# Layer-boundary phase: uneven token chunks, separate schedule tables for the last chunk, squares buffer moved into the weight slab, prefetch moved later

A Trainium2 kernel in raw Bass, reviewed for correctness before it was run.

## The reference

~~~python
import jax, jax.numpy as jnp
from jax import lax
import numpy as np
D_MODEL = 1024
BATCH = 1
SEQ = 128
DEPTH = 4
DEC_BATCH = 1
DEC_SEQ = 1024
PAST_LEN = 128
GRID_W = 64
N_MIXERS = 3
D_INNER = D_MODEL
RMS_EPS = 1e-6
RWKV_HEAD = 64
RWKV_HEADS = D_INNER // RWKV_HEAD
DECAY_LORA = 64
ICL_LORA = 64
GN_EPS = 64e-5
HEAD_DIM = 64
N_HEADS = D_INNER // HEAD_DIM
KV_HEADS = 4
Q_PER_KV = N_HEADS // KV_HEADS
ROPE_FREQS = HEAD_DIM // 4
ROPE_BASE = 10000.0
Q_BLOCK = 128
ATTN_IN_COLS = (N_HEADS + 2 * KV_HEADS) * HEAD_DIM + D_INNER
CONV_W = 3
N_LAYERS_A = (DEPTH + 2) // 3
N_LAYERS_B = (DEPTH + 1) // 3
N_LAYERS_C = DEPTH // 3
kernel_name = 'hybrid_rwkv7_gqa_shortconv_diffusion_step'
def rmsnorm(x, w):
    x32 = x.astype(jnp.float32)
    y = x32 * lax.rsqrt(jnp.mean(x32 * x32, axis=-1, keepdims=True) + RMS_EPS)
    return (y * w.astype(jnp.float32)).astype(x.dtype)
def neighbours(x):
    z = jnp.zeros_like(x[:, :1])
    prev = jnp.concatenate([z, x[:, :-1]], axis=1)
    nxt = jnp.concatenate([x[:, 1:], z], axis=1)
    return prev, nxt
def axial_rope_tables(rows):
    row = jnp.repeat(jnp.arange(rows), GRID_W)
    col = jnp.tile(jnp.arange(GRID_W), rows)
    inv = ROPE_BASE ** (-jnp.arange(ROPE_FREQS, dtype=jnp.float32) / ROPE_FREQS)
    ang = jnp.stack([row, col], axis=-1).astype(jnp.float32)[:, :, None] * inv
    return jnp.cos(ang), jnp.sin(ang)
def rope2d(x, cos, sin):
    xa = x.astype(jnp.float32).reshape(x.shape[:-1] + (2, 2, ROPE_FREQS))
    x1, x2 = xa[..., 0, :], xa[..., 1, :]
    c, s = cos[:, None], sin[:, None]
    out = jnp.stack([x1 * c - x2 * s, x2 * c + x1 * s], axis=-2)
    return out.reshape(x.shape).astype(x.dtype)
def block_attention(q, k, v):
    b, s = q.shape[:2]
    nb = s // Q_BLOCK
    qb = q.reshape(b, nb, Q_BLOCK, KV_HEADS, Q_PER_KV, HEAD_DIM).swapaxes(0, 1)
    scale = HEAD_DIM ** -0.5
    def one_block(qi):
        sc = jnp.einsum('bqkgd,btkd->bkgqt', qi, k).astype(jnp.float32) * scale
        pr = jax.nn.softmax(sc, axis=-1).astype(v.dtype)
        return jnp.einsum('bkgqt,btkd->bqkgd', pr, v)
    o = lax.map(one_block, qb)
    return o.swapaxes(0, 1).reshape(b, s, N_HEADS * HEAD_DIM)
def bidir_delta_scan(r, w, k, v, kk, a, s0):
    def orient(t):
        return jnp.concatenate([t[:, :, :1], jnp.flip(t[:, :, 1:], axis=1)], axis=2)
    xs = tuple(jnp.moveaxis(orient(t), 1, 0) for t in (r, w, k, v, kk, a))
    def step(S, inp):
        r_t, w_t, k_t, v_t, kk_t, a_t = inp
        sa = jnp.einsum('bdhvk,bdhk->bdhv', S, -kk_t)
        S = (S * w_t[..., None, :] + sa[..., None] * (kk_t * a_t)[..., None, :]
             + v_t[..., None] * k_t[..., None, :])
        return S, jnp.einsum('bdhvk,bdhk->bdhv', S, r_t)
    s_final, ys = lax.scan(step, s0, xs)
    return orient(jnp.moveaxis(ys, 0, 1)), s_final
def rwkv_mixer(h, p, j, s0):
    b, s, _ = h.shape
    prev, nxt = neighbours(h)
    xx = 0.5 * (prev + nxt) - h
    xs = h[:, :, None, :] + xx[:, :, None, :] * p['rwkv_mu'][j]
    rkvg = jnp.einsum('bsmd,mde->bsme', xs[:, :, :4], p['rwkv_w_in'][j])
    r, k, v, g = rkvg[:, :, 0], rkvg[:, :, 1], rkvg[:, :, 2], rkvg[:, :, 3]
    xw, xa = xs[:, :, 4], xs[:, :, 5]
    lw = p['rwkv_decay0'][j] + jnp.einsum(
        'bszr,zre->bsze', jnp.tanh(jnp.einsum('bsd,zdr->bszr', xw, p['rwkv_decay1'][j])), p['rwkv_decay2'][j])
    decay = jnp.exp(-jnp.exp(-jax.nn.softplus(-lw.astype(jnp.float32)) - 0.5))
    icl = jax.nn.sigmoid((p['rwkv_icl0'][j] + jnp.einsum(
        'bszr,zre->bsze', jnp.einsum('bsd,zdr->bszr', xa, p['rwkv_icl1'][j]), p['rwkv_icl2'][j])).astype(jnp.float32))
    def heads(t):
        return t.reshape(t.shape[:-1] + (RWKV_HEADS, RWKV_HEAD)).astype(jnp.float32)
    kk = heads(k * p['rwkv_k_k'][j])
    kk = kk / jnp.maximum(jnp.sqrt(jnp.sum(kk * kk, axis=-1, keepdims=True)), 1e-12)
    k_dir = k[:, :, None].astype(jnp.float32) * (1.0 + (icl - 1.0) * p['rwkv_k_a'][j].astype(jnp.float32))
    r_h, v_h, k_h, w_h, a_h = heads(r), heads(v), heads(k_dir), heads(decay), heads(icl)
    def two(t):
        return jnp.broadcast_to(t[:, :, None], (b, s, 2) + t.shape[2:])
    y, s_final = bidir_delta_scan(two(r_h), w_h, k_h, two(v_h), two(kk), a_h, s0)
    y = y.sum(axis=2)
    mu = jnp.mean(y, axis=-1, keepdims=True)
    var = jnp.mean(jnp.square(y - mu), axis=-1, keepdims=True)
    y = ((y - mu) * lax.rsqrt(var + GN_EPS)).reshape(b, s, D_INNER)
    y = y * p['rwkv_gn_w'][j].astype(jnp.float32) + p['rwkv_gn_b'][j].astype(jnp.float32)
    bonus = (jnp.sum(r_h[:, :, None] * k_h * p['rwkv_r_k'][j].astype(jnp.float32), axis=-1, keepdims=True)
             * v_h[:, :, None]).sum(axis=2).reshape(b, s, D_INNER)
    out = ((y + bonus) * jax.nn.silu(g.astype(jnp.float32))).astype(h.dtype)
    return out @ p['rwkv_w_out'][j], s_final.astype(h.dtype)
def attn_qkvg(h, p, j):
    b, s, _ = h.shape
    nq, nk = N_HEADS * HEAD_DIM, KV_HEADS * HEAD_DIM
    proj = h @ p['attn_w_in'][j]
    q = rmsnorm(proj[..., :nq].reshape(b, s, N_HEADS, HEAD_DIM), p['attn_q_norm'][j])
    k = rmsnorm(proj[..., nq:nq + nk].reshape(b, s, KV_HEADS, HEAD_DIM), p['attn_k_norm'][j])
    v = proj[..., nq + nk:nq + 2 * nk].reshape(b, s, KV_HEADS, HEAD_DIM)
    g = proj[..., nq + 2 * nk:]
    return q, k, v, g
def attn_context(h, p, j):
    q, k, v, g = attn_qkvg(h, p, j)
    o = block_attention(q, k, v)
    return (o * jax.nn.silu(g)) @ p['attn_w_out'][j], (k, v)
def attn_latent(h, p, j, k_ctx, v_ctx, cos, sin):
    q, k, v, g = attn_qkvg(h, p, j)
    q, k = rope2d(q, cos, sin), rope2d(k, cos, sin)
    k_all = jnp.concatenate([k, k_ctx.astype(k.dtype)], axis=1)
    v_all = jnp.concatenate([v, v_ctx.astype(v.dtype)], axis=1)
    o = block_attention(q, k_all, v_all)
    return (o * jax.nn.silu(g)) @ p['attn_w_out'][j]
def conv_mixer(h, p, j):
    proj = h @ p['conv_w_in'][j]
    bg, cg, u, g = jnp.split(proj, 4, axis=-1)
    u = cg * u
    prev, nxt = neighbours(u)
    w = p['conv_w'][j]
    u = prev * w[0] + u * w[1] + nxt * w[2] + p['conv_b'][j]
    return (bg * u * jax.nn.silu(g)) @ p['conv_w_out'][j]
def sublayer(x, cond, p, i, mixer_fn):
    ada = jax.nn.silu(cond) @ p['w_ada'][i] + p['b_ada'][i]
    shift, scale, gate = jnp.split(ada[:, None, :], 3, axis=-1)
    h = rmsnorm(x, p['norm_pre'][i]) * (1.0 + scale) + shift
    m, extra = mixer_fn(h)
    return x + gate * rmsnorm(m, p['norm_post'][i]), extra
def setup_inputs(seed: int = 0) -> dict:
    key = jax.random.key(seed)
    ks = iter(jax.random.split(key, 64))
    D, E = D_MODEL, D_INNER
    def nrm(shape, scale):
        return jax.random.normal(next(ks), shape, jnp.float32) * scale
    def uni(shape):
        return jax.random.uniform(next(ks), shape, jnp.float32)
    return {
        'x_prompt': nrm((BATCH, SEQ, D), 1.0),
        'x_sample': nrm((DEC_BATCH, DEC_SEQ, D), 1.0),
        'state_rwkv': nrm((DEC_BATCH, N_LAYERS_A, 2, RWKV_HEADS, RWKV_HEAD, RWKV_HEAD), 0.3),
        'cache_k': nrm((DEC_BATCH, N_LAYERS_B, PAST_LEN, KV_HEADS, HEAD_DIM), 1.0),
        'cache_v': nrm((DEC_BATCH, N_LAYERS_B, PAST_LEN, KV_HEADS, HEAD_DIM), 1.0),
        'c': nrm((DEC_BATCH, D), 1.0),
        'c_ctx': nrm((D,), 1.0),
        'norm_pre': 1.0 + nrm((DEPTH, D), 0.02),
        'norm_post': 1.0 + nrm((DEPTH, D), 0.02),
        'w_ada': nrm((DEPTH, D, 3 * D), 0.5 * D ** -0.5),
        'b_ada': nrm((DEPTH, 3 * D), 0.02),
        'rwkv_mu': uni((N_LAYERS_A, 6, D)),
        'rwkv_w_in': nrm((N_LAYERS_A, 4, D, E), D ** -0.5),
        'rwkv_decay0': nrm((N_LAYERS_A, 2, E), 0.5),
        'rwkv_decay1': nrm((N_LAYERS_A, 2, D, DECAY_LORA), D ** -0.5),
        'rwkv_decay2': nrm((N_LAYERS_A, 2, DECAY_LORA, E), 0.3 * DECAY_LORA ** -0.5),
        'rwkv_icl0': nrm((N_LAYERS_A, 2, E), 0.5),
        'rwkv_icl1': nrm((N_LAYERS_A, 2, D, ICL_LORA), D ** -0.5),
        'rwkv_icl2': nrm((N_LAYERS_A, 2, ICL_LORA, E), 0.3 * ICL_LORA ** -0.5),
        'rwkv_k_k': 0.85 + nrm((N_LAYERS_A, E), 0.02),
        'rwkv_k_a': 1.0 + nrm((N_LAYERS_A, E), 0.02),
        'rwkv_r_k': nrm((N_LAYERS_A, RWKV_HEADS, RWKV_HEAD), 0.1),
        'rwkv_gn_w': 1.0 + nrm((N_LAYERS_A, E), 0.02),
        'rwkv_gn_b': nrm((N_LAYERS_A, E), 0.02),
        'rwkv_w_out': nrm((N_LAYERS_A, E, D), E ** -0.5),
        'attn_w_in': nrm((N_LAYERS_B, D, ATTN_IN_COLS), D ** -0.5),
        'attn_q_norm': 1.0 + nrm((N_LAYERS_B, HEAD_DIM), 0.02),
        'attn_k_norm': 1.0 + nrm((N_LAYERS_B, HEAD_DIM), 0.02),
        'attn_w_out': nrm((N_LAYERS_B, E, D), E ** -0.5),
        'conv_w_in': nrm((N_LAYERS_C, D, 4 * E), D ** -0.5),
        'conv_w': nrm((N_LAYERS_C, CONV_W, E), CONV_W ** -0.5),
        'conv_b': nrm((N_LAYERS_C, E), 0.02),
        'conv_w_out': nrm((N_LAYERS_C, E, D), E ** -0.5),
    }
def reference(x_prompt, x_sample, state_rwkv, cache_k, cache_v, c, c_ctx,
              norm_pre, norm_post, w_ada, b_ada,
              rwkv_mu, rwkv_w_in, rwkv_decay0, rwkv_decay1, rwkv_decay2,
              rwkv_icl0, rwkv_icl1, rwkv_icl2, rwkv_k_k, rwkv_k_a, rwkv_r_k,
              rwkv_gn_w, rwkv_gn_b, rwkv_w_out,
              attn_w_in, attn_q_norm, attn_k_norm, attn_w_out,
              conv_w_in, conv_w, conv_b, conv_w_out):
    p = dict(norm_pre=norm_pre, norm_post=norm_post, w_ada=w_ada, b_ada=b_ada,
             rwkv_mu=rwkv_mu, rwkv_w_in=rwkv_w_in, rwkv_decay0=rwkv_decay0,
             rwkv_decay1=rwkv_decay1, rwkv_decay2=rwkv_decay2, rwkv_icl0=rwkv_icl0,
             rwkv_icl1=rwkv_icl1, rwkv_icl2=rwkv_icl2, rwkv_k_k=rwkv_k_k, rwkv_k_a=rwkv_k_a,
             rwkv_r_k=rwkv_r_k, rwkv_gn_w=rwkv_gn_w, rwkv_gn_b=rwkv_gn_b, rwkv_w_out=rwkv_w_out,
             attn_w_in=attn_w_in, attn_q_norm=attn_q_norm, attn_k_norm=attn_k_norm,
             attn_w_out=attn_w_out, conv_w_in=conv_w_in, conv_w=conv_w, conv_b=conv_b,
             conv_w_out=conv_w_out)
    x = x_prompt
    cond_ctx = c_ctx[None, :]
    new_s, new_k, new_v = [], [], []
    for i in range(DEPTH):
        j, kind = i // N_MIXERS, i % N_MIXERS
        if kind == 0:
            s0 = jnp.zeros((x.shape[0], 2, RWKV_HEADS, RWKV_HEAD, RWKV_HEAD), jnp.float32)
            x, st = sublayer(x, cond_ctx, p, i, lambda h: rwkv_mixer(h, p, j, s0))
            new_s.append(st)
        elif kind == 1:
            x, kv = sublayer(x, cond_ctx, p, i, lambda h: attn_context(h, p, j))
            new_k.append(kv[0])
            new_v.append(kv[1])
        else:
            x, _ = sublayer(x, cond_ctx, p, i, lambda h: (conv_mixer(h, p, j), None))
    y_prompt = x
    rows = x_sample.shape[1] // GRID_W
    cos, sin = axial_rope_tables(rows)
    x = x_sample
    for i in range(DEPTH):
        j, kind = i // N_MIXERS, i % N_MIXERS
        if kind == 0:
            s0 = state_rwkv[:, j].astype(jnp.float32)
            x, _ = sublayer(x, c, p, i, lambda h: rwkv_mixer(h, p, j, s0))
        elif kind == 1:
            x, _ = sublayer(x, c, p, i, lambda h: (attn_latent(h, p, j, cache_k[:, j], cache_v[:, j], cos, sin), None))
        else:
            x, _ = sublayer(x, c, p, i, lambda h: (conv_mixer(h, p, j), None))
    y_sample = x
    return (y_prompt, y_sample, jnp.stack(new_s, axis=1), jnp.stack(new_k, axis=1), jnp.stack(new_v, axis=1))
_drawn_inputs = setup_inputs
def setup_inputs(seed=0):
    import zlib
    import numpy as np
    out = dict(_drawn_inputs(seed))
    spreads = {}
    factors = {'state_rwkv': 5.022,
     'cache_k': 3.099,
     'norm_post': 4.363,
     'rwkv_k_k': 5.922,
     'rwkv_gn_w': 6.891,
     'rwkv_gn_b': 6.189,
     'attn_q_norm': 8.0,
     'attn_k_norm': 2.685,
     'conv_b': 8.0}
    for name, (base, spread) in spreads.items():
        noise = np.random.default_rng([zlib.crc32(name.encode()), seed]).standard_normal(out[name].shape)
        drawn = base * np.exp(spread * noise) if base else spread * noise
        out[name] = __import__('jax').numpy.asarray(drawn.astype(out[name].dtype))
    for name, factor in factors.items():
        out[name] = (out[name] * factor).astype(out[name].dtype)
    return out
~~~

## The kernel before

This version passed the check below.

Parts that the change does not touch are left out, as marked.

~~~python
from contextlib import ExitStack
import math
import numpy as np
import concourse.bass as bass
from concourse import mybir
from concourse.alu_op_type import AluOpType as ALU
ACT = mybir.ActivationFunctionType
F32 = mybir.dt.float32
F32R = mybir.dt.float32r
P = 128
D = 1024
NB = D // P
CTX = 128
LAT = 1024
T = CTX + LAT
NT = T // P
NLT = LAT // P
CH = 3
CW = T // CH
HD = 64
RMS_EPS = 1e-6
GN_EPS = 64e-5
DECAY_SCALE = math.exp(-0.5)
WSLOTS = 2
MIXER = (0, 1, 2, 0)
A_SW0, A_A0, A_R, A_K, A_KK, A_V, A_SW1, A_A1 = range(8)
R_SW, R_A, R_R, R_K, R_KK, R_V = range(6)
class Core:
    pass
def build(nc, io, layers=(0, 1, 2, 3)):
    g = Core()
    g.io = io
    dram = lambda name, shape: nc.dram_tensor(name, shape, F32, kind="Internal").ap()
# ... lines 34 to 38 left out
    with ctx:
        sb = lambda name, shape: ctx.enter_context(nc.sbuf_tensor(name, shape, F32))
# ... lines 41 to 44 left out
        g.x, g.x_r = sb_both("x_resid", [P, NB, T])
        g.slab, g.slab_r = sb_both("w_slab", [P, WSLOTS, NB * P])
        arena_at = -(-nc.sbuf_base // 32) * 32
        g.arena = sb("arena", [P, 4 * NB * T])
        g.big_r = [nc.alloc_sbuf_tensor_at(f"big_r{i}", [P, NB, T], F32R, offset=arena_at + 4 * i * NB * T) for i in range(4)]
        g.w_out = {}
# ... lines 51 to 62 left out
        g.ps = ctx.enter_context(nc.psum_tensor("ps", [P, 8, 512], F32))
        n = NB * T
        g.big = [g.arena[:, i * n:(i + 1) * n].rearrange("p (b t) -> p b t", b=NB) for i in range(4)]
        phase_start(nc, g)
        phase_prenorm(nc, g, layers[0])
        for layer in layers:
            j = layer // 3
            if MIXER[layer] == 0:
                phase_rwkv_project(nc, g, layer, j)
                phase_scan(nc, g, j)
                phase_rwkv_finish(nc, g, j)
            elif MIXER[layer] == 1:
                phase_attention_project(nc, g)
                phase_attention(nc, g)
            else:
                phase_conv(nc, g)
            phase_boundary(nc, g, layer, layer == layers[-1])
CHAN = {}
def chan_layout():
# ... lines 82 to 98 left out
class Sems:
# ... lines 100 to 107 left out
    def __call__(self, *names):
        got = [self.nc.alloc_semaphore(f"{n}_{Sems.phases}") for n in names]
        self.taken += got
        return got[0] if len(got) == 1 else got
ADA_TILES = 4
ADA_GROUPS = 24 // ADA_TILES
def phase_start(nc, g):
    io = g.io
    c = chan_layout()
    with ExitStack() as ctx:
# ... lines 118 to 120 left out
        SLOTS = 2 * ADA_TILES
        wa_in = [sem(f"wa_in{i}") for i in range(2)]
        wsz = NB * 512
        wa = [g.arena[:, i * wsz:(i + 1) * wsz].rearrange("p (k n) -> p k n", k=NB) for i in range(SLOTS)]
        at = SLOTS * wsz
        rows = [g.arena[:, at + i * 512:at + (i + 1) * 512] for i in range(2)]
        at += 1024
        cond = g.arena[:, at:at + 16].rearrange("p (k c) -> p k c", c=2)
        sig = g.arena[:, at + 16:at + 32].rearrange("p (k c) -> p k c", c=2)
        silu = g.arena[:, at + 32:at + 48].rearrange("p (k c) -> p k c", c=2)
        ada = g.ada[:, :, :, :].rearrange("p l n c -> p (l n) c")
        block = ctx.enter_context(nc.Block())
# ... lines 133 to 186 left out
        def _(dve):
# ... lines 188 to 204 left out
            k = 0
            for layer in range(4):
                a = g.ada[:, layer]
                n0 = c["norm_pre"] + 8 * layer
                pre = g.chan[:, n0:n0 + 8].rearrange("p (n o) -> p n o", o=1).to_broadcast([P, 8, 2])
                n1 = c["norm_post"] + 8 * layer
                post = g.chan[:, n1:n1 + 8].rearrange("p (n o) -> p n o", o=1).to_broadcast([P, 8, 2])
                nc.vector.scalar_tensor_tensor(a[:, 8:16, :], a[:, 8:16, :], 1.0, pre, op0=ALU.add, op1=ALU.mult).then_inc(vec_ok, 1)
# ... lines 213 to 217 left out
def norm_matmuls(pe, g, sq, sq_ok, used, banks):
    for b in range(NB):
# ... lines 220 to 223 left out
        mm.then_inc(used, 1)
def phase_prenorm(nc, g, layer):
    h = g.big[0]
    tmp = g.big[1]
    sq = [g.big[2][:, i, :] for i in range(2)]
    ms, root, rstd = g.big[2][:, 2, :], g.big[2][:, 3, :], g.big[2][:, 4, :]
    ada = g.ada[:, layer]
    with ExitStack() as ctx:
        sem = Sems(nc, ctx)
        sq_ok, sq_used, ms_ok, root_ok, rstd_ok, tmp_ok, h_ok, x_st, next_in = sem(
            "sq_ok", "sq_used", "ms_ok", "root_ok", "rstd_ok", "tmp_ok", "h_ok", "x_stored", "next_in")
        block = ctx.enter_context(nc.Block())
        @block.sync
        def _(sp):
            for s in range(WSLOTS):
                sp.dma_start(g.slab[:, s, :], g.io["w"][mixer_slabs(layer) + s]).then_inc(next_in, 16)
            if MIXER[layer] != 2 and layer:
                sp.dma_start(g.x_kept[1], g.x[:, :, :]).then_inc(x_st, 16)
                sp.wait_ge(x_st, 16)
            sp.wait_ge(next_in, 16 * WSLOTS)
        @block.scalar
        def _(act):
# ... lines 246 to 272 left out
def split_slab(nc, g, dve, n, slab_in, proj_done, high_ok, low_ok):
    if n >= WSLOTS:
        dve.wait_ge(slab_in[n % WSLOTS], 16 * (n // WSLOTS))
        dve.wait_ge(proj_done, n - WSLOTS + 1)
    take_high(nc, g.stage_r[:, n % WSLOTS, 0:D], g.slab[:, n % WSLOTS]).then_inc(high_ok, 1)
    dve.wait_ge(high_ok, n + 1)
    nc.vector.tensor_tensor(g.slab_r[:, n % WSLOTS], g.slab[:, n % WSLOTS], g.stage_r[:, n % WSLOTS, 0:D], op=ALU.subtract).then_inc(low_ok, 1)
def split_rows(nc, g, dve, high, low, rows_high_ok, rows_ok):
    for k in range(NB):
# ... lines 282 to 284 left out
def multiply_split(pe, g, high, low, slot, bank, done, rows_ok=None):
    w_high, w_low = g.stage_r[:, slot, 0:D], g.slab_r[:, slot]
    high, low = g.big_r[high], g.big_r[low]
    for k in range(NB):
        if rows_ok is not None:
            pe.wait_ge(rows_ok, k + 1)
        for i, (w, x) in enumerate(((w_high, high), (w_high, low), (w_low, high))):
# ... lines 292 to 295 left out
W_RWKV = 34
def mixer_slabs(layer):
    return w_base(("rwkv", "attn", "conv")[MIXER[layer]], layer // 3)
def w_base(name, j=0):
    if name == "rwkv":
# ... lines 301 to 309 left out
RWKV_MATS = (("decay", 4, 1), ("rate", 5, 1), ("key", 1, NB), ("receptance", 0, NB), ("value", 2, NB), ("gate", 3, NB))
def phase_rwkv_project(nc, g, layer, j):
# ... lines 312 to 326 left out
    KEY, RCP, VAL, GATE = first[2:]
    raw = lambda n: g.slab[:, n % 2] if n < GATE + 2 else g.big[0][:, 3 + n % 2, 0:D]
    turned = [first[m] + i for m in (3, 4, 5) for i in range(2)]
    rows = (slice(0, HD), slice(HD, P))
    chunk = lambda c: slice(c * CW, (c + 1) * CW)
    V, A = nc.vector, nc.scalar
# ... lines 333 to 347 left out
    with ExitStack() as ctx:
# ... lines 349 to 362 left out
        def _(sp):
            def slab(n):
                if n >= GATE + 2:
                    sp.wait_ge(low_ok, n - WSLOTS - KEY)
# ... lines 367 to 395 left out
            def scan_head():
# ... lines 397 to 402 left out
                n = scan_const_layout()["w"]
                sp.dma_start(g.arena[:, at:at + n], g.io["scan_const"][:, 0:n]).then_inc(head_in, 16)
                scan_raw(sp, g, 0, g.arena[:, at + n:at + n + 5 * 512], head_in)
                scan_values(sp, g, 0, g.arena[:, at + n + 5 * 512:at + n + 6 * 512], head_in)
            sp.dma_start(up, g.io["lora_up"][j]).then_inc(up_in, 16)
            for n in range(1, W_RWKV):
                if n <= GATE:
                    slab(n + 1)
                elif n + 2 < W_RWKV:
                    slab(n + 2)
                if KEY + 2 <= n < RCP:
                    store_kk(n - KEY - 2)
                elif RCP < n <= RCP + 2:
                    store_kk(n - RCP + NB - 3)
                if n == GATE:
                    load_kr(0)
                    load_v(0)
                    slab(GATE + 2)
                    load_kr(1)
                    load_v(1)
# ... lines 423 to 440 left out
        def _(pe):
            def lora_down(n):
                for k in range(NB):
                    pe.wait_ge(lora_xs_ok, NB * n + k + 1)
                    for c in range(CH):
                        mm = pe.matmul(g.ps[:, 3 * n + c, 0:CW], g.slab[:, n, k * P:(k + 1) * P], lora_xs[n][:, k, chunk(c)],
                                       start=k == 0, stop=k == NB - 1)
                    if n == 1 and k < NB - 1:
                        mm.then_inc(rows_free, 1)
                mm.then_inc(proj_done, 1)
            def first_keys():
                pe.wait_ge(slab_in[0], 16)
                pe.wait_ge(copied, 1)
                for k in range(NB):
                    pe.wait_ge(xs_ok, k + 1)
                    for c in range(CH):
                        mm = pe.matmul(g.ps[:, c, 0:CW], g.slab[:, 0, k * P:(k + 1) * P], low[:, k, chunk(c)],
                                       start=k == 0, stop=k == NB - 1)
                    if k < NB - 1:
                        mm.then_inc(rows_free, 1)
                mm.then_inc(proj_done, 1)
            def slab(n, m, between):
                s = n % 2
                pe.wait_ge(low_ok, n - 2)
# ... lines 465 to 468 left out
                w_high, w_low = g.stage_r[:, s, 0:D], g.slab_r[:, s]
                fresh, last = n in (KEY + 1, RCP, VAL, GATE), n == first[m] + NB - 1 and m < 5
                for k in range(NB):
                    if fresh:
                        pe.wait_ge(lo_ok, NB * (m - 2) + k + 1)
                    for i, (w, x) in enumerate(((w_high, high), (w_high, low_r), (w_low, high))):
                        for c in range(CH):
                            mm = pe.matmul(g.ps[:, 3 * s + c, 0:CW], w[:, k * P:(k + 1) * P], x[:, k, chunk(c)],
                                           start=k == i == 0, stop=k == NB - 1 and i == 2)
                    if last and k < NB - 1:
                        mm.then_inc(rows_free, 1)
                    if k == NB - 1:
# ... lines 481 to 517 left out
            for n in range(KEY + 1, W_RWKV):
# ... lines 519 to 530 left out
                elif n == W_RWKV - 1:
                    between = {j_: (lambda q=NB - 2 + i // CH, c=i % CH: sums(q, c),) for i, j_ in enumerate((1, 2, 3, 5, 6, 7))}
                slab(n, m, between)
        @block.scalar
        def _(act):
# ... lines 536 to 579 left out
            def high_slab_of(n):
                act.wait_ge(slab_in[n % 2], 16 * (n // 2))
                act.wait_ge(proj_done, n - 1)
                A.copy(g.stage_r[:, n % 2, 0:D], g.slab[:, n % 2]).then_inc(turn_ok, 1)
            def turn(m):
                high_slab_of(first[m])
# ... lines 586 to 800 left out
PAIRS = NT * NB // 2
CTX_PAIRS = NB // 2
HALVES = (slice(0, HD), slice(HD, P))
SCAN_CONST = {}
SCAN_HEAD = 5 * T
# ... lines 806 to 827 left out
def scan_const_layout():
    if not SCAN_CONST:
        at = 0
        for name, n in (("reset", 512), ("gram", 256), ("level", 5 * 128), ("pair", 256), ("y1", 512), ("w", 5 * 512)):
# ... lines 832 to 835 left out
def phase_scan(nc, g, j):
    io = g.io
    at = [0]
    def take(n):
        ap = g.arena[:, at[0]:at[0] + n]
        at[0] += n
        assert at[0] <= 4 * NB * T
        return ap
    lay = scan_const_layout()
# ... lines 845 to 867 left out
    ALL = slice(0, P)
    V, A = nc.vector, nc.scalar
# ... lines 870 to 877 left out
    with ExitStack() as ctx:
# ... lines 879 to 928 left out
        def _(pe):
# ... lines 930 to 1031 left out
            def chain_rhs(c, step):
# ... lines 1033 to 1037 left out
                S = state(c)
# ... lines 1039 to 1239 left out
        def _(dve):
# ... lines 1241 to 1316 left out
            def scaled(c, d, nd, t):
                S = strided(state(c), d * 512 + 2 * slot(c) * HD, (512, nd), (HD, 2), (1, HD))
# ... lines 1319 to 1324 left out
            def chain_state(c, step):
                dve.wait_ge(st_mm, 2 * c + step + 1)
                dve.wait_ge(sm_ok, 3 * c + 1 + step)
                S = strided(state(c), 2 * slot(c) * HD, (512, 2), (1, P))
# ... lines 1329 to 1410 left out
def phase_rwkv_finish(nc, g, j):
# ... lines 1412 to 1417 left out
    V, A = nc.vector, nc.scalar
    with ExitStack() as ctx:
# ... lines 1420 to 1427 left out
        def _(sp):
# ... lines 1429 to 1443 left out
            for s in range(WSLOTS):
                sp.dma_start(g.slab[:, s, :], io_w[w_base("rwkv", j) + W_RWKV + s]).then_inc(ahead_in, 16)
            sp.wait_ge(ahead_in, 16 * WSLOTS)
        @block.tensor
# ... lines 1448 to 1517 left out
def phase_attention_project(nc, g):
# ... lines 1519 to 1527 left out
    V, A = nc.vector, nc.scalar
    QK, SLABS = NB + 2, 2 * NB + 2
    LC = LAT // 2
# ... lines 1531 to 1533 left out
    with ExitStack() as ctx:
# ... lines 1535 to 1542 left out
        def _(sp):
            def slab(n):
                sp.wait_ge(proj_done, n - WSLOTS + 1)
                sp.dma_start(g.slab[:, n % WSLOTS, :], g.io["w"][base + n]).then_inc(slab_in[n % WSLOTS], 16)
            sp.dma_start(rot, g.io["rot"]).then_inc(tab_in, 16)
            sp.dma_start(cos, g.io["cos"]).then_inc(tab_in, 16)
# ... lines 1549 to 1552 left out
            for n in range(2, QK + 4):
                slab(n)
            sp.wait_ge(q_ok, 2 * QK)
            sp.dma_start(g.io["k_out"], keys[:, :, 0:P]).then_inc(out_st, 16)
            for n in range(QK + 4, SLABS):
                slab(n)
            sp.wait_ge(v_ok, 1)
            sp.dma_start(g.io["v_out"], vals[:, 0, :]).then_inc(out_st, 16)
# ... lines 1561 to 1563 left out
        def _(pe):
            def slab(n, between):
                s = n % WSLOTS
                pe.wait_ge(low_ok, n + 1)
# ... lines 1568 to 1599 left out
            def values(t):
# ... lines 1601 to 1609 left out
                mm.then_inc(v_mm, 1)
            slab(0, {})
            for n in range(1, QK + 1):
                slab(n, {1: (lambda n=n: turned(n - 1),), 4: (lambda n=n: norm(n - 1, 0), lambda n=n: norm(n - 1, 1)),
                         6: (lambda n=n: norm(n - 1, 2),)})
            for n in range(QK + 1, SLABS):
                slab(n, {})
            for t in range(NT):
                values(t)
# ... lines 1619 to 1684 left out
ATT_UNITS = NB * NT
# ... lines 1686 to 1692 left out
def phase_attention(nc, g):
# ... lines 1694 to 1699 left out
    V, A = nc.vector, nc.scalar
# ... lines 1701 to 1719 left out
    with ExitStack() as ctx:
# ... lines 1721 to 1725 left out
        def _(sp):
            sp.dma_start(g.x[:, :, :], g.x_kept[1]).then_inc(x_in, 16)
            for s in range(WSLOTS):
                sp.dma_start(g.slab[:, s, :], g.io["w"][w_base("attn") + 18 + s]).then_inc(ahead_in, 16)
            sp.wait_ge(x_in, 16)
            sp.wait_ge(ahead_in, 16 * WSLOTS)
# ... lines 1732 to 1847 left out
def phase_conv(nc, g):
    og, t = g.big[0], g.big[1]
    H_LOW, H_HIGH = 2, 3
    cs, uu, cv, gg, sig = [t[:, i, :] for i in range(5)]
    V, A = nc.vector, nc.scalar
    with ExitStack() as ctx:
# ... lines 1854 to 1860 left out
        def _(sp):
            for n in range(WSLOTS, 4 * NB):
                sp.wait_ge(proj_done, n - WSLOTS + 1)
                sp.dma_start(g.slab[:, n % WSLOTS, :], g.io["w"][w_base("conv") + n]).then_inc(slab_in[n % WSLOTS], 16)
        @block.tensor
        def _(pe):
            def block_of(b, first=False):
                for u in range(4):
# ... lines 1869 to 1871 left out
                    elif u == 3:
                        pe.wait_ge(evacuated, 3 * b + 1)
                    elif not first:
                        pe.wait_ge(evacuated, 3 * b - 1 + u)
                    multiply_split(pe, g, H_HIGH, H_LOW, u % 2, 3 * (u % 2), proj_done, rows_ok if first and u == 0 else None)
# ... lines 1877 to 1888 left out
                    act.wait_ge(silu_ok, b)
                A.activation(as3(sig), slot_view(g.ps[:, 3:6, :]), ACT.Sigmoid).then_inc(sig_ok, 1)
        @block.vector
        def _(dve):
            def next_slab(n):
                if n < 4 * NB:
                    split_slab(nc, g, dve, n, slab_in, proj_done, high_ok, low_ok)
            next_slab(0)
            split_rows(nc, g, dve, H_HIGH, H_LOW, rows_high_ok, rows_ok)
            next_slab(1)
            for b in range(NB):
                dve.wait_ge(proj_done, 4 * b + 1)
                next_slab(4 * b + 2)
                w = lambda i: ch(g, "conv_w", 8 * i + b)
                dve.wait_ge(proj_done, 4 * b + 2)
                dve.wait_ge(c_ok, b + 1)
                V.tensor_tensor(as3(uu), slot_view(g.ps[:, 3:6, :]), as3(cs), op=ALU.mult).then_inc(evacuated, 1)
                next_slab(4 * b + 3)
                dve.wait_ge(evacuated, 3 * b + 1)
                V.tensor_scalar(cv, uu, w(1), ch(g, "conv_b", b), ALU.mult, ALU.add).then_inc(w1_ok, 1)
                dve.wait_ge(w1_ok, b + 1)
                for _, a0, a1 in token_ranges():
                    V.scalar_tensor_tensor(cv[:, a0 + 1:a1], uu[:, a0:a1 - 1], w(0), cv[:, a0 + 1:a1], op0=ALU.mult, op1=ALU.add).then_inc(w0_ok, 1)
                dve.wait_ge(w0_ok, 2 * b + 2)
                for i, (_, a0, a1) in enumerate(token_ranges()):
                    V.scalar_tensor_tensor(cv[:, a0:a1 - 1], uu[:, a0 + 1:a1], w(2), cv[:, a0:a1 - 1], op0=ALU.mult, op1=ALU.add).then_inc(w2_ok, 1)
                dve.wait_ge(w2_ok, 2 * b + 2)
                V.tensor_copy(g.flag[:, 2:3], g.flag[:, 1:2]).then_inc(u_ok, 1)
                dve.wait_ge(proj_done, 4 * b + 3)
                V.tensor_tensor(as3(cv), slot_view(g.ps[:, 0:3, :]), as3(cv), op=ALU.mult).then_inc(evacuated, 1)
                next_slab(4 * b + 4)
                dve.wait_ge(evacuated, 3 * b + 2)
                dve.wait_ge(sig_ok, b + 1)
                V.tensor_tensor(as3(gg), slot_view(g.ps[:, 3:6, :]), as3(sig), op=ALU.mult).then_inc(evacuated, 1)
                next_slab(4 * b + 5)
                dve.wait_ge(evacuated, 3 * b + 3)
                dve.wait_ge(u_ok, b + 1)
                V.tensor_tensor(og[:, b, :], cv, gg, op=ALU.mult).then_inc(silu_ok, 1)
                dve.wait_ge(silu_ok, b + 1)
CHUNKS = ((0, 384), (384, 768), (768, 1152))
ROWS_AT = ((0, 1, 2), (3,), (), (), (4, 5), (6,), (7,), ())
RESIDUAL_AT = ((), (0,), (1, 2, 3), (4, 5, 6), (7,), (), (), ())
SQUARE_AT = ((), (), (0, 1, 2), (3, 4, 5), (6,), (7,), (), ())
RESULT_AT = ((), (), (0,), (1, 2, 3), (4,), (5,), (6,), (7,))
def phase_boundary(nc, g, layer, last):
    kind = MIXER[layer]
    og_at = (0, 2, 0)[kind]
    og, og_r = g.big[og_at], g.big_r[og_at]
    h = og
    base = (w_base("rwkv", layer // 3) + W_RWKV, w_base("attn") + 18, w_base("conv") + 32)[kind]
    n = NB * T
    w_at, rest_at = (n if og_at == 0 else 0), 3 * n
    w_high, w_low = g.w_out[w_at]
    wide = [a1 - a0 for a0, a1 in CHUNKS]
    at, highs = rest_at, []
    for k in range(2):
        size = max(wide[k::2])
        highs.append(g.big_r[3][:, :, :].rearrange("p b t -> p (b t)")[:, at - rest_at:at - rest_at + NB * size].rearrange("p (b t) -> p b t", b=NB))
        at += NB * size
    halves = (w_at + 2 * NB * D, at)
    assert at + 6 * 512 <= 4 * n
    m = [g.arena[:, halves[b // 4] + b % 4 * 512:halves[b // 4] + (b % 4 + 1) * 512] for b in range(NB)]
    flat = g.stage[:, :, :].rearrange("p a b -> p (a b)")
    sq1 = [flat[:, 512 * i:512 * i + 512] for i in range(2)]
    acc1, rstd1 = flat[:, 1024:1536], flat[:, 1536:2048]
    acc2, rstd2 = g.extra[:, 0:512], g.extra[:, 512:1024]
    sq2 = [g.arena[:, at + 2048 + 512 * i:at + 2560 + 512 * i] for i in range(2)]
    gain = lambda b, c: g.ada[:, layer, 16 + b, c:c + 1]
    ahead = 0 if kind == 2 else WSLOTS
    follows = not last
    V, A = nc.vector, nc.scalar
    LAST = len(CHUNKS) - 1
    def pieces(i):
        return [(c, max(r0, CHUNKS[i][0]), min(r1, CHUNKS[i][1])) for c, r0, r1 in token_ranges()
                if max(r0, CHUNKS[i][0]) < min(r1, CHUNKS[i][1])]
    def part(ap, i, a0=None, a1=None):
        start = CHUNKS[i][0]
        return ap[:, 0:wide[i]] if a0 is None else ap[:, a0 - start:a1 - start]
    tokens = lambda i: slice(*CHUNKS[i])
    t_count = lambda i, b: sum(NB * len(pieces(k)) for k in range(i)) + (b + 1) * len(pieces(i))
    added = lambda i, b: (NB - 1) * i + b
    with ExitStack() as ctx:
        sem = Sems(nc, ctx)
        wh_ok, wl_ok, row_high_ok, row_ok, unit_mm, m_ok = sem("wh_ok", "wl_ok", "row_high_ok", "row_ok", "unit_mm", "m_ok")
        sq1_ok, acc1_ok, sum1_mm, ms1_ok, ln1_ok, rstd1_ok, t_ok, x_ok = sem(
            "sq1_ok", "acc1_ok", "sum1_mm", "ms1_ok", "ln1_ok", "rstd1_ok", "t_ok", "x_ok")
        sq2_ok, acc2_ok, sum2_mm, last_mm, ms2_ok, ln2_ok, rstd2_ok, u_ok, h_ok, x_st, next_in = sem(
            "sq2_ok", "acc2_ok", "sum2_mm", "last_mm", "ms2_ok", "ln2_ok", "rstd2_ok", "u_ok", "h_ok", "x_stored", "next_in")
        slab_in = [sem(f"slab_in{i}") for i in range(WSLOTS)]
        block = ctx.enter_context(nc.Block())
        bank = lambda i, b: (NB * i + b) % 6
        @block.sync
        def _(sp):
            for b in range(ahead, NB):
                if b >= WSLOTS:
                    sp.wait_ge(wl_ok, b - WSLOTS + 1)
                sp.dma_start(g.slab[:, b % WSLOTS, :], g.io["w"][base + b]).then_inc(slab_in[b % WSLOTS], 16)
            if follows:
                sp.wait_ge(wl_ok, NB)
                for s in range(WSLOTS):
                    sp.dma_start(g.slab[:, s, :], g.io["w"][mixer_slabs(layer + 1) + s]).then_inc(next_in, 16)
                sp.wait_ge(next_in, 16 * WSLOTS)
            dest = g.io["y"] if last else g.x_kept[1] if MIXER[layer + 1] != 2 else None
            if dest is not None:
                for i in range(LAST + 1):
                    sp.wait_ge(x_ok, NB * (i + 1))
                    sp.dma_start(dest[:, :, tokens(i)], g.x[:, :, tokens(i)]).then_inc(x_st, 16)
                sp.wait_ge(x_st, 16 * (LAST + 1))
        @block.tensor
        def _(pe):
            def unit(i, b):
                u = NB * i + b
                if i == 0:
                    pe.wait_ge(wl_ok, b + 1)
                if u >= 6:
                    pe.wait_ge(m_ok, u - 5)
                for k in range(NB):
                    if b == 0:
                        pe.wait_ge(row_ok, NB * i + k + 1)
                    for j, (w, r) in enumerate(((w_high, highs[i % 2][:, k, 0:wide[i]]), (w_high, og_r[:, k, tokens(i)]),
                                                (w_low, highs[i % 2][:, k, 0:wide[i]]))):
                        mm = pe.matmul(g.ps[:, bank(i, b), 0:wide[i]], w[:, b, k * P:(k + 1) * P], r,
                                       start=k == j == 0, stop=k == NB - 1 and j == 2)
                mm.then_inc(unit_mm, 1)
            def sum1(i):
                pe.wait_ge(acc1_ok, added(i, NB - 1))
                if i:
                    pe.wait_ge(ms1_ok, i)
                pe.matmul(g.ps[:, 6, 0:wide[i]], g.ones[:, :], part(acc1, i), start=True, stop=True).then_inc(sum1_mm, 1)
            def sum2(i):
                pe.wait_ge(acc2_ok, added(i, NB - 1))
                if i:
                    pe.wait_ge(ms2_ok, i)
                pe.matmul(g.ps[:, 7, 0:wide[i]], g.ones[:, :], part(acc2, i), start=True, stop=True).then_inc(sum2_mm, 1)
            for i in range(LAST + 1):
                for b in range(NB):
                    unit(i, b)
                    if i and b == 0:
                        sum1(i - 1)
                    if i and b == 6 and not last:
                        sum2(i - 1)
            sum1(LAST)
            if not last:
                pe.wait_ge(ms2_ok, LAST)
                for b in range(NB):
                    pe.wait_ge(sq2_ok, NB * LAST + b + 1)
                    pe.matmul(g.ps[:, 7, 0:wide[LAST]], g.ones[:, :], part(sq2[b % 2], LAST), start=b == 0, stop=b == NB - 1).then_inc(last_mm, 1)
        @block.scalar
        def _(act):
            def high_slab_of(b):
                if b >= ahead:
                    act.wait_ge(slab_in[b % WSLOTS], 16 * ((b - ahead) // WSLOTS + 1))
                A.copy(w_high[:, b, :], g.slab[:, b % WSLOTS, :]).then_inc(wh_ok, 1)
            def square1(i, b):
                u = NB * i + b
                act.wait_ge(unit_mm, u + 1)
                if b >= 2:
                    act.wait_ge(acc1_ok, added(i, max(b - 2, 1)))
                elif i:
                    act.wait_ge(acc1_ok, added(i - 1, b + NB - 2))
                A.activation(part(sq1[b % 2], i), g.ps[:, bank(i, b), 0:wide[i]], ACT.Square).then_inc(sq1_ok, 1)
            def result(i, b):
                if i:
                    act.wait_ge(x_ok, NB * (i - 1) + b + 1)
                A.copy(part(m[b], i), g.ps[:, bank(i, b), 0:wide[i]]).then_inc(m_ok, 1)
            def root1(i):
                act.wait_ge(ms1_ok, i + 1)
                A.activation(part(rstd1, i), part(rstd1, i), ACT.Ln).then_inc(ln1_ok, 1)
                act.wait_ge(ln1_ok, i + 1)
                A.activation(part(rstd1, i), part(rstd1, i), ACT.Exp, scale=-0.5).then_inc(rstd1_ok, 1)
            def square2(i, b):
                act.wait_ge(x_ok, NB * i + b + 1)
                if b >= 2 and i < LAST:
                    act.wait_ge(acc2_ok, added(i, max(b - 2, 1)))
                elif b >= 2:
                    act.wait_ge(last_mm, b - 1)
                elif i:
                    act.wait_ge(acc2_ok, added(i - 1, b + NB - 2))
                A.activation(part(sq2[b % 2], i), g.x[:, b, tokens(i)], ACT.Square).then_inc(sq2_ok, 1)
            def root2(i):
                act.wait_ge(ms2_ok, i + 1)
                A.activation(part(rstd2, i), part(rstd2, i), ACT.Ln).then_inc(ln2_ok, 1)
                act.wait_ge(ln2_ok, i + 1)
                A.activation(part(rstd2, i), part(rstd2, i), ACT.Exp, scale=-0.5).then_inc(rstd2_ok, 1)
            def shifted(i, b):
                act.wait_ge(u_ok, NB * i + b + 1)
                for c, a0, a1 in pieces(i):
                    A.activation(h[:, b, a0:a1], h[:, b, a0:a1], ACT.Identity, bias=g.ada[:, layer + 1, b, c:c + 1],
                                 scale=g.ada[:, layer + 1, 8 + b, c:c + 1]).then_inc(h_ok, 1)
            high_slab_of(0)
            high_slab_of(1)
            for i in range(LAST + 1):
                for b in range(NB):
                    square1(i, b)
                    if i == 0:
                        result(i, b)
                        if b + 2 < NB:
                            high_slab_of(b + 2)
                        continue
                    for k in RESULT_AT[b]:
                        result(i, k)
                    if b == 0:
                        root1(i - 1)
                    if last:
                        continue
                    for k in SQUARE_AT[b]:
                        square2(i - 1, k)
                    if b == 6:
                        root2(i - 1)
                    if b == 7 and i < LAST:
                        for k in range(NB):
                            shifted(i - 1, k)
            root1(LAST)
            if not last:
                for b in range(NB):
                    square2(LAST, b)
                    shifted(LAST - 1, b)
                root2(LAST)
                for b in range(NB):
                    shifted(LAST, b)
                act.wait_ge(h_ok, t_count(LAST, NB - 1))
        @block.vector
        def _(dve):
            def low_slab_of(b):
                dve.wait_ge(wh_ok, b + 1)
                V.tensor_tensor(w_low[:, b, :], g.slab[:, b % WSLOTS, :], w_high[:, b, :], op=ALU.subtract).then_inc(wl_ok, 1)
            def split_row(i, k):
                if i >= 2 and k == 0:
                    dve.wait_ge(unit_mm, NB * (i - 1))
                high = highs[i % 2][:, k, 0:wide[i]]
                V.tensor_copy(high, og[:, k, tokens(i)]).then_inc(row_high_ok, 1)
                dve.wait_ge(row_high_ok, NB * i + k + 1)
                V.tensor_tensor(og_r[:, k, tokens(i)], og[:, k, tokens(i)], high, op=ALU.subtract).then_inc(row_ok, 1)
            def add1(i, b):
                dve.wait_ge(sq1_ok, NB * i + b + 1)
                if b == 0:
                    return
                if b == 1:
                    if i:
                        dve.wait_ge(sum1_mm, i)
                    first = part(sq1[0], i)
                else:
                    dve.wait_ge(acc1_ok, added(i, b - 1))
                    first = part(acc1, i)
                V.tensor_tensor(part(acc1, i), first, part(sq1[b % 2], i), op=ALU.add).then_inc(acc1_ok, 1)
            def mean1(i):
                dve.wait_ge(sum1_mm, i + 1)
# ... lines 2136 to 2144 left out
                V.tensor_tensor(g.x[:, b, tokens(i)], part(m[b], i), g.x[:, b, tokens(i)], op=ALU.add).then_inc(x_ok, 1)
            def add2(i, b):
                dve.wait_ge(sq2_ok, NB * i + b + 1)
                if b == 0:
                    return
                if b == 1:
                    if i:
                        dve.wait_ge(sum2_mm, i)
                    first = part(sq2[0], i)
                else:
                    dve.wait_ge(acc2_ok, added(i, b - 1))
                    first = part(acc2, i)
                V.tensor_tensor(part(acc2, i), first, part(sq2[b % 2], i), op=ALU.add).then_inc(acc2_ok, 1)
            def mean2(i):
                if i < LAST:
                    dve.wait_ge(sum2_mm, i + 1)
                else:
                    dve.wait_ge(last_mm, NB)
                V.tensor_scalar(part(rstd2, i), g.ps[:, 7, 0:wide[i]], 1.0 / D, RMS_EPS, ALU.mult, ALU.add).then_inc(ms2_ok, 1)
            def scaled(i, b):
                if b == 0:
                    dve.wait_ge(rstd2_ok, i + 1)
                V.tensor_tensor(h[:, b, tokens(i)], g.x[:, b, tokens(i)], part(rstd2, i), op=ALU.mult).then_inc(u_ok, 1)
            split_row(0, 0)
            low_slab_of(0)
            for k in range(1, NB):
                split_row(0, k)
            low_slab_of(1)
            for i in range(LAST + 1):
                for b in range(NB):
                    add1(i, b)
                    if i == 0 and b + 2 < NB:
                        low_slab_of(b + 2)
                    if i and b == 0:
                        mean1(i - 1)
                    if i < LAST:
                        for k in ROWS_AT[b]:
                            split_row(i + 1, k)
                    if i:
                        for k in RESIDUAL_AT[b]:
                            residual(i - 1, k)
                            if k and not last:
                                add2(i - 1, k - 1)
                        if b == 5 and not last:
                            add2(i - 1, NB - 1)
                        if b == 6 and not last:
                            mean2(i - 1)
                        if b == 7 and i < LAST and not last:
                            for k in range(NB):
                                scaled(i - 1, k)
            mean1(LAST)
            if not last:
                for b in range(NB):
                    scaled(LAST - 1, b)
            for b in range(NB):
                residual(LAST, b)
            if not last:
                mean2(LAST)
                for b in range(NB):
                    scaled(LAST, b)
                dve.wait_ge(u_ok, NB * (LAST + 1))
            else:
                dve.wait_ge(x_ok, NB * (LAST + 1))
def constants():
    t = np.arange(P)
    row, col = t[:, None], t[None, :]
    out = {}
    half, src_t = np.arange(P) % HD, np.arange(P)[:, None] % HD
    col64 = np.arange(HD)[None, :]
    lay = scan_const_layout()
    sc = np.zeros((P, lay["_"]), np.float32)
    put = lambda name, a: sc.__setitem__((slice(None), slice(lay[name], lay[name] + a[0].size)), a.reshape(P, -1))
    reset = np.ones((P, 4, 2, HD), np.float32)
    reset[..., 0] = 0
    put("reset", reset)
    put("gram", np.stack([np.concatenate([src_t < col64, src_t <= col64], 1), np.concatenate([src_t > col64, src_t >= col64], 1)], 1))
    levels = np.zeros((P, 5, 2, 2, 32), np.float32)
    w = np.zeros((P, 5, 2, 2, 2, HD), np.float32)
    for k in range(1, 6):
        n = 1 << k
        for d in range(2):
            cc = np.arange(32)
            colk = (cc // n * 2 * n + d * n + cc % n)[None, :]
            odd = (src_t // n) % 2 == 1
            region = odd & (src_t // n == colk // n + 1) if d == 0 else ~odd & (src_t // n == colk // n - 1)
# ... lines 2230 to 2237 left out
    put("y1", np.tile(same, (1, 8)))
# ... lines 2239 to 2263 left out
def layout(i):
# ... lines 2265 to 2270 left out
    hd = np.tile(f["attn_q_norm"][0], 2)[:, None], np.tile(f["attn_k_norm"][0], 2)[:, None]
# ... lines 2272 to 2297 left out
OUTS = {"y": (P, NB, T), "state_out": (2, NB, P, 2, HD), "k_out": (P, 2, P), "v_out": (P, 256)}
def program(nc, arrays, **kw):
    io = {k: nc.dram_tensor(f"in_{k}", a.shape, F32, kind="ExternalInput").ap() for k, a in arrays.items()}
    io.update({k: nc.dram_tensor(f"out_{k}", s, F32, kind="ExternalOutput").ap() for k, s in OUTS.items()})
# ... lines 2302 to 2320 left out
~~~

## The change

The boundary phase splits its tokens into chunks of 512, 384 and 256 instead of three of 384, so that the last chunk, whose tail nothing overlaps, is the shortest. The larger high-part buffers leave no arena room for the second-norm squares, so `sq2` moves into the weight slab, which is idle once the output weights are split. The next layer's slabs are therefore prefetched only after the last sum of squares. During the last chunk, separate tables spread residuals and squares more evenly and pull PSUM evacuation forward; in every chunk after the first, the second-norm mean moves one unit later.

~~~diff
--- before.py
+++ after.py
@@ -1924,13 +1924,16 @@
                 dve.wait_ge(evacuated, 3 * b + 3)
                 dve.wait_ge(u_ok, b + 1)
                 V.tensor_tensor(og[:, b, :], cv, gg, op=ALU.mult).then_inc(silu_ok, 1)
                 dve.wait_ge(silu_ok, b + 1)
-CHUNKS = ((0, 384), (384, 768), (768, 1152))
+CHUNKS = ((0, 512), (512, 896), (896, 1152))
 ROWS_AT = ((0, 1, 2), (3,), (), (), (4, 5), (6,), (7,), ())
 RESIDUAL_AT = ((), (0,), (1, 2, 3), (4, 5, 6), (7,), (), (), ())
 SQUARE_AT = ((), (), (0, 1, 2), (3, 4, 5), (6,), (7,), (), ())
 RESULT_AT = ((), (), (0,), (1, 2, 3), (4,), (5,), (6,), (7,))
+RESIDUAL_LAST = ((), (0, 1), (2, 3), (4, 5), (6, 7), (), (), ())
+SQUARE_LAST = ((), (0,), (1, 2), (3, 4), (5, 6), (7,), (), ())
+RESULT_LAST = ((), (0,), (1, 2), (3, 4), (5,), (6,), (7,), ())
 def phase_boundary(nc, g, layer, last):
     kind = MIXER[layer]
     og_at = (0, 2, 0)[kind]
     og, og_r = g.big[og_at], g.big_r[og_at]
@@ -1945,15 +1948,15 @@
         size = max(wide[k::2])
         highs.append(g.big_r[3][:, :, :].rearrange("p b t -> p (b t)")[:, at - rest_at:at - rest_at + NB * size].rearrange("p (b t) -> p b t", b=NB))
         at += NB * size
     halves = (w_at + 2 * NB * D, at)
-    assert at + 6 * 512 <= 4 * n
+    assert at + 4 * 512 <= 4 * n
     m = [g.arena[:, halves[b // 4] + b % 4 * 512:halves[b // 4] + (b % 4 + 1) * 512] for b in range(NB)]
     flat = g.stage[:, :, :].rearrange("p a b -> p (a b)")
     sq1 = [flat[:, 512 * i:512 * i + 512] for i in range(2)]
     acc1, rstd1 = flat[:, 1024:1536], flat[:, 1536:2048]
     acc2, rstd2 = g.extra[:, 0:512], g.extra[:, 512:1024]
-    sq2 = [g.arena[:, at + 2048 + 512 * i:at + 2560 + 512 * i] for i in range(2)]
+    sq2 = [g.slab[:, i, 0:512] for i in range(2)]
     gain = lambda b, c: g.ada[:, layer, 16 + b, c:c + 1]
     ahead = 0 if kind == 2 else WSLOTS
     follows = not last
     V, A = nc.vector, nc.scalar
@@ -1982,19 +1985,19 @@
             for b in range(ahead, NB):
                 if b >= WSLOTS:
                     sp.wait_ge(wl_ok, b - WSLOTS + 1)
                 sp.dma_start(g.slab[:, b % WSLOTS, :], g.io["w"][base + b]).then_inc(slab_in[b % WSLOTS], 16)
-            if follows:
-                sp.wait_ge(wl_ok, NB)
-                for s in range(WSLOTS):
-                    sp.dma_start(g.slab[:, s, :], g.io["w"][mixer_slabs(layer + 1) + s]).then_inc(next_in, 16)
-                sp.wait_ge(next_in, 16 * WSLOTS)
             dest = g.io["y"] if last else g.x_kept[1] if MIXER[layer + 1] != 2 else None
             if dest is not None:
                 for i in range(LAST + 1):
                     sp.wait_ge(x_ok, NB * (i + 1))
                     sp.dma_start(dest[:, :, tokens(i)], g.x[:, :, tokens(i)]).then_inc(x_st, 16)
                 sp.wait_ge(x_st, 16 * (LAST + 1))
+            if follows:
+                sp.wait_ge(last_mm, NB)
+                for s in range(WSLOTS):
+                    sp.dma_start(g.slab[:, s, :], g.io["w"][mixer_slabs(layer + 1) + s]).then_inc(next_in, 16)
+                sp.wait_ge(next_in, 16 * WSLOTS)
         @block.tensor
         def _(pe):
             def unit(i, b):
                 u = NB * i + b
@@ -2024,9 +2027,9 @@
                 for b in range(NB):
                     unit(i, b)
                     if i and b == 0:
                         sum1(i - 1)
-                    if i and b == 6 and not last:
+                    if i and b == 7 and not last:
                         sum2(i - 1)
             sum1(LAST)
             if not last:
                 pe.wait_ge(ms2_ok, LAST)
@@ -2057,8 +2060,10 @@
                 act.wait_ge(ln1_ok, i + 1)
                 A.activation(part(rstd1, i), part(rstd1, i), ACT.Exp, scale=-0.5).then_inc(rstd1_ok, 1)
             def square2(i, b):
                 act.wait_ge(x_ok, NB * i + b + 1)
+                if i == b == 0:
+                    act.wait_ge(wl_ok, NB)
                 if b >= 2 and i < LAST:
                     act.wait_ge(acc2_ok, added(i, max(b - 2, 1)))
                 elif b >= 2:
                     act.wait_ge(last_mm, b - 1)
@@ -2084,17 +2089,17 @@
                         result(i, b)
                         if b + 2 < NB:
                             high_slab_of(b + 2)
                         continue
-                    for k in RESULT_AT[b]:
+                    for k in (RESULT_LAST if i == LAST else RESULT_AT)[b]:
                         result(i, k)
                     if b == 0:
                         root1(i - 1)
                     if last:
                         continue
-                    for k in SQUARE_AT[b]:
+                    for k in (SQUARE_LAST if i == LAST else SQUARE_AT)[b]:
                         square2(i - 1, k)
-                    if b == 6:
+                    if b == 7:
                         root2(i - 1)
                     if b == 7 and i < LAST:
                         for k in range(NB):
                             shifted(i - 1, k)
@@ -2180,15 +2185,15 @@
                     if i < LAST:
                         for k in ROWS_AT[b]:
                             split_row(i + 1, k)
                     if i:
-                        for k in RESIDUAL_AT[b]:
+                        for k in (RESIDUAL_LAST if i == LAST else RESIDUAL_AT)[b]:
                             residual(i - 1, k)
                             if k and not last:
                                 add2(i - 1, k - 1)
                         if b == 5 and not last:
                             add2(i - 1, NB - 1)
-                        if b == 6 and not last:
+                        if b == 7 and not last:
                             mean2(i - 1)
                         if b == 7 and i < LAST and not last:
                             for k in range(NB):
                                 scaled(i - 1, k)
~~~

## The check

The check is the build for the chip, then a run in the instruction-level simulator with its race detector on. The run must end, and the outputs must be finite and agree with the reference within bounds. The ways it can end:

A. it passes
B. a data race: two accesses to the same memory (SBUF, PSUM or DRAM) that nothing orders, a PSUM bank conflict among them
C. a semaphore race: a wait that different increments can meet, or an increment or clear that is not ordered with a wait and can change what the wait sees
D. deadlock or hang: instructions wait on each other for ever, whether the build finds the cycle, the simulator stops, or the run times out
E. NaN or inf turns up in an output or on the way
F. wrong values: finite, but they differ from the reference by more than the check allows
G. a read of memory that was never written or still holds another tile's data, or an access out of bounds
H. the build refuses the kernel: no space, an operand or instruction that the hardware rules do not allow, or a check of the builder such as low-precision accumulation
I. the chip stops the program with an error

## The review, before the run

**Arena space.** `wide` is 512, 384, 256 and n = 9216. `highs` takes 8·512 + 8·384 = 7168 words from 3n, so `m[4..7]` at `at` ends exactly at 4n, which meets `assert at + 4 * 512 <= 4 * n`. `m[0..3]` fills the 2048 words after the 16384 words of `w_high` and `w_low`. Safe.

**Shapes.** A 512-column fp32 output fills exactly one PSUM bank. `sq1`, `acc1`, `rstd1`, `acc2` and `rstd2` were already 512 wide. `pieces` still gives 2, 1, 1 if the ranges split at 128, so `t_count` holds.

**`highs[0]` used again by chunk 2.** `split_row(2, 0)` waits `unit_mm` 8, which is all of chunk 0. Safe.

**`sq2` in the slab.** The last slab readers are the high copies on ACT and the low subtractions on DVE. `square2(0, 0)` waits `wl_ok` 8, and each low subtraction waited `wh_ok`. Later writes follow on ACT in program order. `square2(2, 1)` waits `acc2_ok` 14, so every DVE reader is finished. The prefetch waits `last_mm` 8, after PE has read the last square. Safe.

**SP order.** The stores of x now come first and need only `x_ok`. `last_mm` gets exactly 8 increments when `follows` is true. No other engine waits on `next_in`. Safe.

**`sum2`, `mean2` and `root2` at b = 7.** PE issues `sum2(i-1)` after `unit(i, 7)`, which needs `m_ok` 10 or 18, and both are reached by b = 3. DVE runs `mean2` before `scaled`, and ACT runs `root2` before `shifted`. No cycle.

**Last-chunk waits.** DVE at b = 2 runs `residual(1, 2)`, `add2(1, 1)`, `residual(1, 3)`, `add2(1, 2)`. ACT at b = 2 needs `x_ok` 11 before `square2(1, 1)`, and that is already given. The same holds at b = 3 and 4. No deadlock.

**PSUM evacuation in the last chunk: least trusted.** `result` waits only on `x_ok`, to free `m[b]`:
`act.wait_ge(x_ok, NB * (i - 1) + b + 1)`
It has no wait on the matmuls that fill its bank. That ordering comes only from an earlier `square1(i, b)` on ACT, which holds `act.wait_ge(unit_mm, u + 1)`. The tables must therefore never name a k greater than b.

`RESULT_AT` obeys this in every entry. `RESULT_LAST = ((), (0,), (1, 2), (3, 4), (5,), (6,), (7,), ())` names 4 at b = 3, 5 at b = 4, 6 at b = 5 and 7 at b = 6.

Take b = 3 in chunk 2. ACT has waited `unit_mm` ≥ 20, which covers units up to 19. `result(2, 4)` then reads the bank of unit 20, which is 20 % 6 = 2, and needs `unit_mm` ≥ 21. Its own wait is `x_ok` ≥ 13, that is `residual(1, 4)`. `RESIDUAL_LAST` places that in DVE's b = 3 step, behind `add1(2, 3)` and `sq1_ok` 20. Nothing on that path depends on unit 20.

On the other side, `unit(2, 4)` waits `m_ok` ≥ 15, which is `result(1, 6)`. PE may therefore be writing bank 2 while ACT copies it. The same gap exists for unit 21 in bank 3, unit 22 in bank 4 and unit 23 in bank 5.

The Trainium skill's PSUM page says a TensorE write and a ScalarE read of one bank and quadrant at the same time collide, and that the chip does not arbitrate. If timing is unlucky, `m` also receives a partial sum or an earlier unit, and y is wrong. An ordering-based detector reports it even if PE happens to be ahead. The first boundary, after layer 0, already contains it.

**Numerics.** The arithmetic is unchanged apart from chunk grouping.

Chances: A 4%, B 88%, C 1%, D 2%, E 1%, F 2%, G 1%, H 1%, I 0%.

Forecast: B.

## The result

The version failed with a data race.

~~~text
PsumBankConflict: PSUM bank conflict (core 0): Activation READ(ps) and the earlier PE WRITE(ps) both use PSUM bank 2, partitions 0-31, and nothing orders them: the earlier instruction is PE instruction #14787 and engine Activation is only synchronized with PE instructions through #14763. Two engines may not access one 2048-byte PSUM bank within the same 32-partition quadrant at the same time, reads included and whether or not their bytes overlap (here partitions 0-127 on PE and 0-127 on Activation): the bank is one single-ported RAM per partition and the hardware does not arbitrate. On trn2 the NEFF runs to completion and NRT reports TRAINIUM_NC_ERROR_TYPE_PSUM_COLLISION (NRT_EXEC_COMPLETED_WITH_ERR, code 1004), a colliding read can return corrupted data and a colliding Activation or DVE write is mostly dropped; measured for every pairing of a PE write, an Activation read or write and a DVE read or write in one block, clean across quadrants and across banks. Order the two with a semaphore wait, or put them on different banks. (neuron-cc's scheduler fences such pairs, in a pass concourse does not run; Tile serializes the accesses to each PSUM bank.)
Prior Instruction I-24329 :  PE Matmult out=[dt.float32@ps_set+1024:[[4096, 128], [1, 256]]] in=[dt.float32r@big_r3_54_set+3584:[[9216, 128], [1, 256]], dt.float32r@w_out9216_1_58_set+4992:[[8192, 128], [1, 128]]] start_tensor_calc=False stop_tensor_calc=True tile_size=(128, 128) tile_position=(0, 0)  update:S[unit_mm_6]++1
Current Instruction I-24603 : ACT TensorCopy wait:S[x_ok_6]>=13 out=[dt.float32@arena_set+34816:[[36864, 128], [1, 256]]] in=[dt.float32@ps_set+1024:[[4096, 128], [1, 256]]]  update:S[m_ok_6]++1
~~~

## The repair

A later version passed the same check. Against the failing version:

~~~diff
--- before.py
+++ after.py
@@ -1926,19 +1926,19 @@
                 V.tensor_tensor(og[:, b, :], cv, gg, op=ALU.mult).then_inc(silu_ok, 1)
                 dve.wait_ge(silu_ok, b + 1)
 CHUNKS = ((0, 512), (512, 896), (896, 1152))
 ROWS_AT = ((0, 1, 2), (3,), (), (), (4, 5), (6,), (7,), ())
 RESIDUAL_AT = ((), (0,), (1, 2, 3), (4, 5, 6), (7,), (), (), ())
 SQUARE_AT = ((), (), (0, 1, 2), (3, 4, 5), (6,), (7,), (), ())
 RESULT_AT = ((), (), (0,), (1, 2, 3), (4,), (5,), (6,), (7,))
 RESIDUAL_LAST = ((), (0, 1), (2, 3), (4, 5), (6, 7), (), (), ())
 SQUARE_LAST = ((), (0,), (1, 2), (3, 4), (5, 6), (7,), (), ())
-RESULT_LAST = ((), (0,), (1, 2), (3, 4), (5,), (6,), (7,), ())
+RESULT_LAST = ((), (0,), (1, 2), (3,), (4,), (5,), (6,), (7,))
 def phase_boundary(nc, g, layer, last):
     kind = MIXER[layer]
     og_at = (0, 2, 0)[kind]
     og, og_r = g.big[og_at], g.big_r[og_at]
     h = og
     base = (w_base("rwkv", layer // 3) + W_RWKV, w_base("attn") + 18, w_base("conv") + 32)[kind]
     n = NB * T
     w_at, rest_at = (n if og_at == 0 else 0), 3 * n
     w_high, w_low = g.w_out[w_at]
~~~

## Why

**The fault.** The new table `RESULT_LAST` lets ACT copy an output block out of PSUM one step before ACT has waited for the matmuls that fill it.

`result(i, k)` carries a single wait, `act.wait_ge(x_ok, NB * (i - 1) + b + 1)`. That wait frees the destination `m[b]` and says nothing about the source bank. The only wait on ACT for the unit matmuls is in `square1`: `act.wait_ge(unit_mm, u + 1)`. At step b of chunk i it covers units up to `NB * i + b`, so a table entry k at step b is ordered only if k ≤ b.

`RESULT_AT` respects this in every row. The faulty row is `RESULT_LAST = ((), (0,), (1, 2), (3, 4), (5,), (6,), (7,), ())`, which names 4 at b = 3, 5 at b = 4, 6 at b = 5 and 7 at b = 6.

**How the message arises.**

- **The read.** The ACT copy waits for `x_ok_6` ≥ 13 and is 256 wide. With i = 2, `NB * (2 - 1) + b + 1` = 13 gives b = 4, so it is `result(2, 4)`. Its output offset 34816 is `m[4]`, since 3·9216 + 7168 = 34816. Its input offset 1024 is bank 2, and (8·2 + 4) % 6 = 2.
- **The write.** The PE operand offset 4992 is 4·1024 + 7·128, so b = 4 and k = 7. The other offset 3584 is 7·512, which is k = 7 in `highs[0]`. With the stop flag and the `unit_mm` update, this is the last matmul of `unit(2, 4)`.
- **The gap.** The two instruction numbers, #14787 and #14763, differ by 24. One unit is 8·3 = 24 matmuls, and no other matmul is issued between units (2, 3) and (2, 4). ACT was therefore ordered only through the end of `unit(2, 3)`, which is what `square1(2, 3)` gave it at b = 3.

The wait for `x_ok` does not help. It comes from `residual(1, 4)` on DVE at b = 3, and nothing on that path waits for unit 20. In the other direction, `unit(2, 4)` waits for `m_ok` ≥ 15, which is `result(1, 6)`, so PE is free to write bank 2 at that time.

**The repair.** It changes only `RESULT_LAST`, whose tail becomes `(3,), (4,), (5,), (6,), (7,)` at b = 3 to 7. Every entry is now at most b. `result(2, 4)` runs at b = 4, behind `square1(2, 4)` and its wait for `unit_mm` ≥ 21. That supplies a real order between the last matmul and the copy, so it is a cure and does not merely quiet the checker. The same shift closes units 21, 22 and 23 in banks 3, 4 and 5, which the stopped run did not get to report.

The later evacuation starves nobody. `unit(2, 7)` is the last unit and needs `m_ok` ≥ 18, which is `result(2, 1)` at b = 2.

The repair leaves the rest of the change in place: the 512/384/256 chunks, `sq2` in the slab, the later prefetch, `RESIDUAL_LAST`, `SQUARE_LAST` and the move to b = 7. A version with all of these passed, so none of them is the fault.

**Not settled.** The message does not show whether the copied values were wrong in this run. The suffix `_6` and `w_out9216` fit the boundary after layer 0, but the lines that number the phases are left out. Adding a `unit_mm` wait to `result` while keeping the early entries is not among the runs shown.

## On a chip

Yes, if the copy and the matmuls overlap in time: the tool message and the Trainium skill's PSUM page both say that a TensorE write and a ScalarE read of one bank and quadrant are not arbitrated, that the run ends with status 1004, and that the read can return wrong data. By the code, a copy that runs early would also take a partial sum or the older contents of the bank into `m`. Whether the two overlap on a given run depends on timing, which nothing shown measures.

## The review in hindsight

The review was right in letter, place and mechanism. The deciding step was to notice that `result` borrows its order from another call: "That ordering comes only from an earlier `square1(i, b)` on ACT". That gave a rule for the table, "never name a k greater than b".

It then tested both tables row by row and picked out the first offending entry. It predicted `result(2, 4)`, bank 2, a wait for `x_ok` ≥ 13 and ACT covered only through unit 19. The message bears out all four.

It also followed the `x_ok` wait back to `residual(1, 4)` and found no dependence on unit 20. That argued against a hidden order through DVE; the opening lines of `residual` are left out above, and the message's "nothing orders them" settles the point. Its safe findings on the slab, the arena and the prefetch are consistent with the repaired version, which keeps those parts and passes.

## What to carry to other kernels

When a schedule table moves an operation earlier, list every order the operation needs and find the line that gives each one; an order that came from a neighbouring call in program order can be lost without any wait being edited. Here `residual` and `square2` act on the finished chunk `i - 1`, while `result` acts on the chunk still being computed, so tables that look alike obey different limits. For a PSUM bank, check the reader's wait against the matmul that completes the bank, because a wait that frees the destination need not protect the source.
